# A change to a kernel

A Trainium2 kernel in Tile. Each change is traced through the code before it is run; then its result is given, and at the end why.

## The inputs

From the reference program:

~~~python
D_MODEL = 2048
BATCH = 1
SEQ = 256
DEPTH = 2
CHUNK = 64
N_MIXERS = 2
N_A = (DEPTH + N_MIXERS - 1) // N_MIXERS
N_B = DEPTH // N_MIXERS
NORM_EPS = 1e-6
SGU_BLOCK = 128
SGU_WIDTH = 2 * D_MODEL
SGU_GROUPS = 16
SGU_GROUP_DIM = SGU_WIDTH // SGU_GROUPS
MLA_HEADS = 16
Q_LORA_RANK = 448
KV_LORA_RANK = 512
QK_NOPE_DIM = 128
QK_ROPE_DIM = 64
V_HEAD_DIM = 128
MLA_WIDTH = MLA_HEADS * V_HEAD_DIM
ROPE_THETA = 10000.0
Q_BLOCK = 128
N_MIXERS_2 = 3
HEAD_DIM = 64
ROPE_DIM = HEAD_DIM // 4
ROPE_THETA_2 = 500000.0
NORM_EPS_2 = 1e-5
A_HEADS = D_MODEL // HEAD_DIM
A_KV_HEADS = A_HEADS // 8
A_GROUP = A_HEADS // A_KV_HEADS
A_WIDTH = A_HEADS * HEAD_DIM
A_KV_WIDTH = A_KV_HEADS * HEAD_DIM
A_IN = 2 * A_WIDTH + 2 * A_KV_WIDTH
A_WINDOW = 128
A_QBLOCK = 128
B_HEADS = D_MODEL // HEAD_DIM
B_KV_GROUPS = 4
B_GROUP = B_HEADS // B_KV_GROUPS
B_WIDTH = B_HEADS * HEAD_DIM
B_KV_WIDTH = B_KV_GROUPS * HEAD_DIM
B_N_BRANCH = 3
CMP_BLOCK = 32
CMP_STRIDE = 16
SLC_BLOCK = 64
def setup_inputs(seed=0):
    out = dict(first_inputs(seed))
    for name, value in second_inputs(seed + 1).items():
        if name != "x":
            out[name + "_2"] = value
    return out
def setup_inputs(seed=0):
    import zlib
    import numpy as np
    out = dict(_drawn_inputs(seed))
    spreads = {}
    factors = {'ada_b': 2.928,
     'sgu_norm_g': 5.804,
     'sgu_b_s': 4.799,
     'mla_q_norm_g': 8.0,
     'mla_kv_norm_g': 3.65,
     'norm_w_2': 8.0,
     'final_norm_w_2': 7.806,
     'a_sinks_2': 4.903,
     'b_cmp_k_pos_2': 8.0,
     'b_cmp_v_pos_2': 16.032}
    for name, (base, spread) in spreads.items():
        noise = np.random.default_rng([zlib.crc32(name.encode()), seed]).standard_normal(out[name].shape)
        drawn = base * np.exp(spread * noise) if base else spread * noise
        out[name] = __import__('jax').numpy.asarray(drawn.astype(out[name].dtype))
    for name, factor in factors.items():
        out[name] = (out[name] * factor).astype(out[name].dtype)
    return out
~~~

## The kernel

This version passes the check below. Parts that the changes do not touch are left out, as marked.

~~~python
from contextlib import ExitStack
import numpy as np
import concourse.bass as bass
import concourse.tile as tile
from concourse import mybir
F32 = mybir.dt.float32
F32R = mybir.dt.float32r
AF = mybir.ActivationFunctionType
ALU = mybir.AluOpType
AX = mybir.AxisListType.X
PSUM = bass.MemoryType.PSUM
P = 128
T = 256
# ... lines 14 to 16 left out
CST_COLS = {}
def _constants():
    parts = []
    col = 0
    def add(name, a):
        nonlocal col
        CST_COLS[name] = (col, col + a.shape[1])
        col += a.shape[1]
        parts.append(a.astype(np.float32))
    q = np.arange(P)[:, None]
    k = np.arange(P)[None, :]
    zero = np.zeros((P, P), np.float32)
    caus = np.where(k <= q, 0.0, NEG)
    add("ident", np.eye(P))
    add("band", np.where(k > q, 0.0, NEG))
    add("caus", caus)
    add("zero", zero)
    add("caus2", caus)
# ... lines 35 to 43 stand in the diff
    add("hsel", (np.arange(P)[:, None] // 16 == np.arange(8)[None, :]).astype(np.float32))
    inv2 = (np.float32(500000.0) ** (-np.arange(0, 16, 2, dtype=np.float32) / np.float32(16))).astype(np.float32)
    add("inv2", np.broadcast_to(inv2, (P, 8)))
    return np.ascontiguousarray(np.concatenate(parts, axis=1))
CST = _constants()
class Kern:
    def __init__(self, ctx, tc, aps):
# ... lines 51 to 55 left out
        self.wr = e(tc.tile_pool(name="wraw", bufs=3))
        self.wh = e(tc.tile_pool(name="whi", bufs=4))
        self.wl = e(tc.tile_pool(name="wlo", bufs=4))
        self.bp = e(tc.tile_pool(name="blk", bufs=28))
# ... lines 60 to 62 left out
        self.pa = e(tc.tile_pool(name="acc", bufs=3, space=PSUM))
        self.dp = e(tc.tile_pool(name="dram", bufs=1, space=bass.MemoryType.DRAM))
        self.last_w = None
        self.side, self.rate, self.due, self.mod, self.gp = [], 0.0, 0.0, {}, []
        self.px = e(tc.tile_pool(name="aux", bufs=5, space=PSUM))
    def blk(self, shape, dt=F32, name="b"):
        return self.bp.tile(shape, dt, tag="blk", name=name)
    def prob(self, name="p"):
        return self.pp.tile([P, 384], F32, tag="p", name=name)
    def acc(self, shape=None, name="acc"):
        return self.pa.tile(shape or [P, 512], F32, tag="acc", name=name)
    def aux(self, shape=None, name="aux"):
        return self.px.tile(shape or [P, 512], F32, tag="aux", name=name)
    def tiny(self, shape, name):
        return self.tp.tile(shape, F32, tag=name, name=name)
    def sm(self, shape, name):
        return self.sp.tile(shape, F32, tag=name, name=name)
    def setup(self):
        nc, cp, a = self.nc, self.cp, self.aps
        self.cst = cp.tile([P, CST.shape[1]], F32, name="cst")
        nc.scalar.dma_start(out=self.cst[:, 0:P], in_=a["cst"][:, 0:P])
        C = lambda n: self.cst[:, CST_COLS[n][0]:CST_COLS[n][1]]
        self.C = C
        self.ident = C("ident")
# ... lines 87 to 90 left out
        def ld(dst, src):
            nc.scalar.dma_start(out=dst, in_=src)
# ... lines 93 to 106 left out
        ps = self.aux()
        nc.tensor.transpose(ps[:, 0:104], r1[0:104, :], self.ident[0:104, 0:104])
        nc.tensor.transpose(ps[:, 104:200], r2[0:96, :], self.ident[0:96, 0:96])
# ... lines 110 to 116 left out
        self.kpos = cc[:, 104:120]
        self.vpos = cc[:, 120:136]
# ... lines 119 to 127 left out
        for j in range(4):
            self.w_dma(self.x[j], self.x_src(j))
    def w_dma(self, dst, src):
        prev = self.last_w
        if prev is None:
            self.last_w = self.nc.sync.dma_start(out=dst, in_=src)
        else:
            with self.tc.issue_after(prev.ins):
                self.last_w = self.nc.sync.dma_start(out=dst, in_=src)
    def x_src(self, j):
        return self.xd[:, j * 512:(j + 1) * 512].rearrange("(t p) n -> p t n", p=P)
    def reload_x(self, j):
        b = self.blk([P, 2, 512], F32, "xr")
        self.w_dma(b, self.x_src(j))
# ... lines 142 to 146 left out
    def hi_lo(self, hi, lo, src):
        self.nc.scalar.activation(hi, src, AF.Copy)
        self.nc.vector.tensor_tensor(lo, src, hi.bitcast(F32), op=ALU.subtract)
    def split_w(self, raw, p, kt, n):
        nc = self.nc
        parts = []
        m = kt // 2
        for b in range(2):
            s = raw[0:p, b * m * n:(b + 1) * m * n]
            hi = self.wh.tile([P, 1024], F32R, tag="h", name="whi")[0:p, 0:m * n]
            lo = self.wl.tile([P, 1024], F32R, tag="l", name="wlo")[0:p, 0:m * n]
            self.hi_lo(hi, lo, s)
            parts.append([x.rearrange("p (k n) -> p k n", k=m) for x in (hi, lo)])
        return lambda k: (parts[k // m][0][:, k % m, :], parts[k // m][1][:, k % m, :])
    def load_w(self, src):
        p, kt, n = src.shape
        raw = self.wr.tile([P, 2048], F32, tag="w", name="wraw")
        self.w_dma(raw[0:p, 0:kt * n].rearrange("p (k n) -> p k n", k=kt), src)
        return self.split_w(raw, p, kt, n)
    def mm3(self, out, lh, ll, rh, rl, start, stop):
        mm = self.nc.tensor.matmul
# ... lines 168 to 181 stand in the diff
        self.due += self.rate
        while self.due >= 1.0 and self.side:
            self.due -= 1.0
            if next(self.side[0], None) is None:
                self.side.pop(0)
        if not self.side:
            self.due = 0.0
# ... lines 189 to 194 left out
    def project(self, xT, w, c0, n, groups=None, ps=None, last=True):
        groups = range(len(xT)) if groups is None else groups
        first = ps is None
        ps = ps or [self.acc(name=f"acc{t}") for t in range(2)]
        for i, g in enumerate(groups):
            wt = self.load_w(self.wsrc(w, 4 * g, c0, n))
            self.xs_tile(ps, xT, 4 * g, wt, 4, n, first and i == 0, last and i == len(groups) - 1)
            self.tick()
        return ps
    def out_chunks(self, yT, w):
        for j in range(4):
            yield j, self.project(yT, w, j * 512, 512)
# ... lines 207 to 211 left out
    def rstd(self, out, ss, dim, eps):
        nc = self.nc
        n = ss.shape[1]
        nc.gpsimd.tensor_scalar(out, ss, 1.0 / dim, eps, op0=ALU.mult, op1=ALU.add)
        nc.gpsimd.tensor_tensor(out, out, self.mhalf[:, 0:n], op=ALU.pow)
    def sumsq(self, src, out):
        junk = self.sp.tile([P, 512], mybir.dt.bfloat16, tag="junk", name="junk")
        self.nc.scalar.activation(junk[:, 0:src.shape[1]], src, AF.Square, accum_out=out)
    def make_hT(self, src, gain, shift=None):
        return [self.hT_group(g, src, gain, shift) for g in range(KT // 4)]
    def hT_group(self, g, src, gain, shift=None):
        nc = self.nc
        if True:
            hi = self.blk([P, 4, T], F32R, "hT_hi")
            lo = self.blk([P, 4, T], F32R, "hT_lo")
            for h in range(2):
                ps = self.aux([P, 2, T])
                for kk in range(2):
                    for t in range(2):
                        nc.tensor.transpose(ps[:, kk, t * P:(t + 1) * P], src(t, 4 * g + 2 * h + kk), self.ident)
                if shift is not None:
                    tmp = self.blk([P, 2, T], F32, "hTt")
                for kk in range(2):
                    k = 4 * g + 2 * h + kk
                    gc = gain[:, k:k + 1]
                    if shift is None:
                        nc.scalar.activation(hi[:, 2 * h + kk, :], ps[:, kk, :], AF.Copy, scale=gc)
                        nc.vector.scalar_tensor_tensor(
                            lo[:, 2 * h + kk, :], ps[:, kk, :], gc, hi[:, 2 * h + kk, :].bitcast(F32),
                            op0=ALU.mult, op1=ALU.subtract)
                    else:
                        nc.vector.tensor_scalar(tmp[:, kk, :], ps[:, kk, :], gc, shift[:, k:k + 1],
                                                op0=ALU.mult, op1=ALU.add)
                if shift is not None:
                    self.hi_lo(hi[:, 2 * h:2 * h + 2, :], lo[:, 2 * h:2 * h + 2, :], tmp)
            return hi, lo
    def ada_acc(self, i, cols):
        nc, a = self.nc, self.aps
        acc = self.blk([P, 2, 512], F32, "adacc")
        for k2 in range(8):
            w = self.wr.tile([P, 2048], F32, tag="w", name="adaw")
            wv = w.rearrange("p (k s n) -> p k s n", k=2, s=2)
            for s, c0 in enumerate(cols):
                self.w_dma(wv[:, :, s, :], a["ada_w"][i, k2 * 256:(k2 + 1) * 256, c0:c0 + 512].rearrange(
                    "(k p) n -> p k n", p=P))
            for k in range(2):
                kk = 2 * k2 + k
                if kk == 0:
                    nc.scalar.activation(acc, wv[:, k], AF.Copy, scale=self.cond[:, 0:1])
                else:
                    nc.vector.scalar_tensor_tensor(acc, wv[:, k], self.cond[:, kk:kk + 1], acc,
                                                   op0=ALU.mult, op1=ALU.add)
            if k2 < 7:
                yield True
        self.acc_out = acc
# ... lines 267 to 285 left out
    def ada_gate(self, i):
        nc, a = self.nc, self.aps
        for half in range(2):
            c0 = 4096 + half * 1024
            yield from self.ada_acc(i, (c0, c0 + 512))
            gp = self.blk([P, 1024], F32, "gp")
# ... lines 292 to 329 left out
        for j, ps in self.out_chunks(yT, w):
# ... lines 331 to 343 left out
        self.gp = []
# ... lines 345 to 354 left out
    def sgu(self):
# ... lines 356 to 384 left out
        for q in range(2):
            w = self.blk([P, 8, P], F32, "wsT")
            for h in range(2):
                ps = self.aux([P, 4, P])
                for j in range(4):
                    nc.tensor.transpose(ps[:, j, :], wsv[:, 8 * q + 4 * h + j, :], self.ident)
# ... lines 391 to 394 left out
            wsT.append(w)
        stats = self.sm([P, 2, 8, 6], "bnst")
        v = []
        for j in range(8):
# ... lines 399 to 404 left out
            v.append(b)
# ... lines 406 to 408 left out
        rv = self.sm([P, 2], "vrstd")
        self.rstd(rv, mv[:, :, 1], 1.0, 1e-6)
        for j in range(8):
            gb = self.sp.tile([P, 512], F32, tag="ng", name="ng")
            nc.scalar.dma_start(out=gb, in_=a["sgu_norm_g"][0, j * 512:(j + 1) * 512].partition_broadcast(P))
            for t in range(2):
                nc.vector.scalar_tensor_tensor(v[j][:, t, :], v[j][:, t, :], mv[:, t, 0:1], gb,
                                               op0=ALU.subtract, op1=ALU.mult)
                nc.scalar.activation(v[j][:, t, :], v[j][:, t, :], AF.Copy, scale=rv[:, t:t + 1])
        u = []
        for j in range(8):
            ps = self.project(hT, win, j * 512, 512, [2, 3])
            b = part[8 + j]
            for t in range(2):
                nc.vector.tensor_tensor(b[:, t, :], ps[t], b[:, t, :], op=ALU.add)
                nc.scalar.activation(b[:, t, :], b[:, t, :], AF.Gelu)
                pm = self.aux()
                for g in range(2):
                    gg = 2 * j + g
                    s = slice(g * 256, (g + 1) * 256)
                    nc.tensor.matmul(pm[:, s], wsT[gg // 8][:, gg % 8, :], v[j][:, t, s], start=True, stop=True)
                    nc.vector.scalar_tensor_tensor(b[:, t, s], pm[:, s], self.bs[:, gg:gg + 1], b[:, t, s],
                                                   op0=ALU.add, op1=ALU.mult)
            u.append(b)
        yT = []
        for j in range(8):
            ps = self.project(hT, win, 8192 + j * 512, 512)
            zs = self.blk([P, 2, 512], F32, "zs")
            for t in range(2):
                nc.scalar.activation(zs[:, t, :], ps[t], AF.Silu)
                nc.vector.tensor_tensor(zs[:, t, :], zs[:, t, :], u[j][:, t, :], op=ALU.mult)
            yT.append(self.flip(zs))
        self.drain()
        self.side.append(self.ada_gate(0))
        self.rate = 1.0
        self.post_ada(0, yT, a["sgu_w_out"][0])
    def flip(self, src):
        nc = self.nc
        hi = self.blk([P, 4, T], F32R, "yT_hi")
        lo = self.blk([P, 4, T], F32R, "yT_lo")
        for h in range(2):
            ps = self.aux([P, 2, T])
            for kk in range(2):
                for t in range(2):
                    nc.tensor.transpose(ps[:, kk, t * P:(t + 1) * P],
                                        src[:, t, (2 * h + kk) * P:(2 * h + kk + 1) * P], self.ident)
            self.hi_lo(hi[:, 2 * h:2 * h + 2, :], lo[:, 2 * h:2 * h + 2, :], ps)
        return hi, lo
    def flip_f32(self, src):
        nc = self.nc
        res = self.blk([P, 4, T], F32, "zT")
        for h in range(2):
            ps = self.aux([P, 2, T])
            for kk in range(2):
                for t in range(2):
                    nc.tensor.transpose(ps[:, kk, t * P:(t + 1) * P], src(2 * h + kk, t), self.ident)
            nc.scalar.activation(res[:, 2 * h:2 * h + 2, :], ps, AF.Copy)
        return res
    def mla(self):
        nc, a = self.nc, self.aps
        win, wuq, wukv = a["mla_w_in"][0], a["mla_w_uq"][0], a["mla_w_ukv"][0]
        if 1 not in self.mod:
            self.side.append(self.ada_cols(1, range(4)))
            self.drain()
        xn = self.pre_ada(False)
        hT = self.make_hT(xn, *self.mod[1])
# ... lines 475 to 481 stand in the diff
            for t in range(2):
                nc.scalar.activation(ct[t][:, j * 512:(j + 1) * 512], ps[t], AF.Copy)
                if j == 0:
                    self.sumsq(ct[t][:, 0:448], ss[:, t, 0:1])
# ... lines 486 to 493 stand in the diff
        rq = self.sm([P, 2], "rq")
        rk = self.sm([P, 2], "rk")
        self.rstd(rq, sq[:, :, 0], 448, 1e-6)
        self.rstd(rk, sq[:, :, 1], 512, 1e-6)
        for t in range(2):
            nc.vector.tensor_scalar(ct[t][:, 0:448], ct[t][:, 0:448], rq[:, t:t + 1], None, op0=ALU.mult)
            nc.vector.tensor_scalar(ct[t][:, 448:960], ct[t][:, 448:960], rk[:, t:t + 1], None, op0=ALU.mult)
        lat = []
        for off, w, gc in ((0, 112, self.qg), (448, 128, self.kvg)):
            hi = self.blk([P, 4, T], F32R, "lat_hi")
            lo = self.blk([P, 4, T], F32R, "lat_lo")
            for h in range(2):
                ps = self.aux([P, 2, T])
                for kk in range(2):
                    k = 2 * h + kk
                    for t in range(2):
                        nc.tensor.transpose(ps[0:w, kk, t * P:(t + 1) * P],
                                            ct[t][:, off + k * w:off + (k + 1) * w], self.ident)
                    nc.scalar.activation(hi[0:w, k, :], ps[0:w, kk, :], AF.Copy, scale=gc[0:w, k:k + 1])
                    nc.vector.scalar_tensor_tensor(lo[0:w, k, :], ps[0:w, kk, :], gc[0:w, k:k + 1],
# ... lines 514 to 537 stand in the diff
            zs = self.blk([P, 2, 512], F32, "zs")
            for t in range(2):
                nc.scalar.activation(zs[:, t, :], ps[t], AF.Silu)
            zT.append(self.flip_f32(lambda k, t, zs=zs: zs[:, t, k * P:(k + 1) * P]))
        wq = wuq.rearrange("(k p) (h e) -> p k h e", p=112, e=192)
        wkv = wukv.rearrange("(k p) (h e) -> p k h e", p=P, e=256)
        def load_heads(src4):
            p, kt, h, e = src4.shape
            raw = self.wr.tile([P, 2048], F32, tag="w", name="wraw")
            rv = raw[0:p].rearrange("p (k h e) -> p k h e", k=kt, h=h)
# ... lines 548 to 568 stand in the diff
                ps = self.acc([P, 2, T])
                for i in range(2):
                    h = 2 * b + i
                    for k in range(4):
                        hs = slice(h * P, (h + 1) * P)
                        self.mm3(ps[:, i, :], w(k)[0][:, hs], w(k)[1][:, hs], xh[0:width, k, :],
                                 xl[0:width, k, :], k == 0, k == 3)
                self.hi_lo(dst_hi[:, 2 * b:2 * b + 2, :], dst_lo[:, 2 * b:2 * b + 2, :], ps)
        yT = []
        scale = float(192.0 ** -0.5)
# ... lines 579 to 602 stand in the diff
            v = self.blk([P, 2, 512], F32, "vv")
            for t in range(2):
                nc.scalar.activation(v[:, t, :], pv[t], AF.Copy)
            rq_ = qr[g]
            yh = self.blk([P, 4, T], F32R, "yT_hi")
# ... lines 608 to 614 stand in the diff
                ps = self.aux([P, 384], "sc")
                for t in range(2):
                    n = P * (t + 1)
# ... lines 618 to 626 stand in the diff
                                                   op0=ALU.add, op1=ALU.min, accum_out=nm[:, t:t + 1])
                    nc.scalar.activation(e, e, AF.Exp, bias=nm[:, t:t + 1], scale=-1.0, accum_out=ls[:, t:t + 1])
                nc.vector.reciprocal(ls, ls)
                self.norm_probs(pe, ls)
            def flip(h):
                pts[h] = self.flip_probs(pes.pop(h))
            def mix(h):
                hp, i = h // 2, h % 2
                if i == 0:
                    pos[hp] = self.aux([P, 2, T], "po")
                po, pT = pos[hp], pts.pop(h)
                vs = slice(h * P, (h + 1) * P)
                nc.tensor.matmul(po[:, i, :], v[:, 0, vs], pT[:, 0:256], start=True, stop=False)
                nc.tensor.matmul(po[:, i, P:T], v[:, 1, vs], pT[:, 256:384], start=False, stop=True)
                if i == 1:
                    y = self.blk([P, 2, T], F32, "y")
                    nc.vector.tensor_tensor(y, po, zT[g][:, 2 * hp:2 * hp + 2, :], op=ALU.mult)
                    self.hi_lo(yh[:, 2 * hp:2 * hp + 2, :], yl[:, 2 * hp:2 * hp + 2, :], y)
            self.pipeline(4, (0, softmax), (1, flip), (2, mix))
            yT.append((yh, yl))
        self.drain()
        self.post_ada(1, yT, a["mla_w_out"][0])
    def rope_tables(self):
        nc, a = self.nc, self.aps
        pi = self.cp.tile([P, 2], mybir.dt.int32, name="posi")
        self.w_dma(pi, a["positions_2"].rearrange("o (t p) -> p (o t)", p=P))
        pf = self.sm([P, 2], "posf")
        nc.vector.tensor_copy(pf, pi)
        ang = self.sm([P, 2, 8], "ang")
        for t in range(2):
            nc.vector.tensor_scalar(ang[:, t, :], self.C("inv2"), pf[:, t:t + 1], None, op0=ALU.mult)
        n = self.sm([P, 2, 8], "angn")
        magic = 12582912.0
        nc.vector.tensor_scalar(n, ang, 0.15915494309189535, None, op0=ALU.mult)
        nc.vector.tensor_scalar(n, n, magic, None, op0=ALU.add)
        nc.vector.tensor_scalar(n, n, magic, None, op0=ALU.subtract)
# ... lines 663 to 665 left out
        for c in (c1, c2, c3):
            nc.vector.scalar_tensor_tensor(ang, n, -c, ang, op0=ALU.mult, op1=ALU.add)
# ... lines 668 to 673 left out
        nc.vector.tensor_scalar(sh, ang, two_pi / 4, None, op0=ALU.add)
        nc.vector.tensor_scalar(wrap, sh, two_pi / 2, -two_pi, op0=ALU.is_gt, op1=ALU.mult)
        nc.vector.tensor_tensor(sh, sh, wrap, op=ALU.add)
        for dst, src in ((self.sin2, ang), (self.cos2, sh)):
            nc.vector.tensor_scalar(src, src, pi_lo, -pi_lo, op0=ALU.min, op1=ALU.max)
            nc.scalar.activation(dst, src, AF.Sin)
    def rope2(self, v, t):
        nc = self.nc
        v = v.rearrange("p h r d -> p (h r) d")
        n = v.shape[1]
        cb = self.cos2[:, t, :][:, None, :].to_broadcast([P, n, 8])
        sb = self.sin2[:, t, :][:, None, :].to_broadcast([P, n, 8])
        x1, x2 = v[:, :, 0:8], v[:, :, 8:16]
        w = self.blk([P, 4, 16, 8], F32, "rope2")[:, :, 0:n, :]
        nc.vector.tensor_tensor(w[:, 0], x1, cb, op=ALU.mult)
        nc.vector.tensor_tensor(w[:, 1], x2, sb, op=ALU.mult)
        nc.vector.tensor_tensor(w[:, 2], x2, cb, op=ALU.mult)
        nc.vector.tensor_tensor(w[:, 3], x1, sb, op=ALU.mult)
        nc.vector.tensor_tensor(x1, w[:, 0], w[:, 1], op=ALU.subtract)
        nc.vector.tensor_tensor(x2, w[:, 2], w[:, 3], op=ALU.add)
    def residual(self, i, yT, w):
# ... lines 695 to 697 left out
        for j, ps in self.out_chunks(yT, w):
# ... lines 699 to 701 left out
            x.append(b)
# ... lines 703 to 707 left out
    def norm_probs(self, pe, r):
        self.nc.vector.tensor_scalar(pe[:, 0:P], pe[:, 0:P], r[:, 0:1], None, op0=ALU.mult)
        self.nc.scalar.activation(pe[:, P:384], pe[:, P:384], AF.Copy, scale=r[:, 1:2])
    def evac(self, ps, r, n=512, func=AF.Copy, name="tok"):
# ... lines 712 to 715 left out
    def evac_dup(self, ps, r, off, n, name="dup"):
        res = []
        for t in range(2):
            b = self.blk([P, n, 2, 64], F32, name)
            src = ps[t][:, off:off + 64 * n].rearrange("p (h d) -> p h d", d=64)[:, :, None, :].to_broadcast(
                [P, n, 2, 64])
# ... lines 722 to 740 stand in the diff
        lo = self.blk([P, 4, T], F32R, "q_lo")
        for b in range(2):
            ps = self.aux([P, 2, T])
            for i in range(2):
                h = h0 + 2 * b + i
                for t in range(2):
                    nc.tensor.transpose(ps[:, i, t * P:(t + 1) * P], q[t][:, h].rearrange("p r d -> p (r d)"),
                                        self.ident)
            self.hi_lo(hi[:, 2 * b:2 * b + 2, :], lo[:, 2 * b:2 * b + 2, :], ps)
        return hi, lo
    def scores(self, out, q, h, t, keys):
        ts = slice(t * P, (t + 1) * P)
        self.nc.tensor.matmul(out, q[0][:, h, ts], keys, start=True, stop=False)
        self.nc.tensor.matmul(out, q[1][:, h, ts], keys, start=False, stop=True)
# ... lines 755 to 767 stand in the diff
    def layer_a(self):
        nc, a = self.nc, self.aps
        win = a["a_w_in_2"][0]
        hT = self.make_hT(self.x_blk, self.normw[0])
        r = [self.x_rstd(t, 1e-5) for t in range(2)]
        nsink = self.cp.tile([P, 32], F32, name="nsink")
        self.w_dma(nsink, a["a_sinks_2"][0].partition_broadcast(P))
        sink = self.cp.tile([P, 32], F32, name="sink")
        nc.vector.tensor_copy(sink, nsink)
        nc.vector.tensor_scalar(nsink, nsink, -1.0, None, op0=ALU.mult)
        ps = self.project(hT, win, 2048, 512)
        kd = self.evac_dup(ps, r, 0, 4)
        vz = self.blk([P, 2, 256], F32, "vz")
        self.values(vz, ps, r, 256)
# ... lines 782 to 788 stand in the diff
            zT.append(self.flip_f32(lambda k, t, zs=zs: zs[:, t, k * P:(k + 1) * P]))
        yT = []
        scale = 0.125
        for g in range(4):
            q = self.evac_dup(self.project(hT, win, g * 512, 512), r, 0, 8)
# ... lines 794 to 797 left out
            qd, pes, pts, pos = {}, {}, {}, {}
            def softmax(h):
# ... lines 800 to 802 left out
                pe = pes[h] = self.prob("pexp")
# ... lines 804 to 806 left out
                ps = self.aux([P, 384], "sc")
                for t in range(2):
# ... lines 809 to 811 left out
                    self.scores(o, qd[h // 4], h % 4, t, k2[:, g, 0:n])
# ... lines 813 to 821 left out
            def flip(h):
                pts[h] = self.flip_probs(pes.pop(h))
            def mix(h):
# ... lines 825 to 827 left out
                if hp == 0:
                    pos[h4] = self.aux([P, 2, T], "po")
                po = pos[h4]
                gs = slice(64 * g, 64 * g + 64)
                for b in range(2):
                    for i in range(2):
                        nc.tensor.matmul(po[64 * i:64 * i + 64, hp, b * P:T], vz[:, b, gs],
                                         pts[h - 1 + i][:, 256 * b:256 + P * b], start=(b == 0), stop=(b == 1))
                if hp == 1:
                    y = self.blk([P, 2, T], F32, "y")
                    nc.vector.tensor_tensor(y, po, zT[g][:, 2 * h4:2 * h4 + 2, :], op=ALU.mult)
                    self.hi_lo(yh[:, 2 * h4:2 * h4 + 2, :], yl[:, 2 * h4:2 * h4 + 2, :], y)
            self.pipeline(8, (0, softmax), (1, flip), (2, mix))
            yT.append((yh, yl))
        self.residual(2, yT, a["a_w_out_2"][0])
    def compress(self, kd, pos, w1, w2, out_cb):
        nc = self.nc
        kT = self.blk([P, 4, T], F32, "kcT")
        for gp in range(2):
            ps = self.aux([P, 2, T])
            for i in range(2):
                g = 2 * gp + i
                for t in range(2):
                    nc.tensor.transpose(ps[:, i, t * P:(t + 1) * P], kd[t][:, g].rearrange("p r d -> p (r d)"),
                                        self.ident)
            nc.scalar.activation(kT[0:64, 2 * gp:2 * gp + 2, :], ps[0:64], AF.Copy)
            nc.scalar.activation(kT[64:128, 2 * gp:2 * gp + 2, 0:255], ps[64:128, :, 1:256], AF.Copy)
        S = self.blk([P, 16, 60], F32, "cS")
        for lp in range(16):
            nc.vector.tensor_scalar(S[:, lp, :].rearrange("p (g c) -> p g c", g=4),
                                    kT[:, :, 2 * lp:2 * lp + 225:16], pos[:, lp:lp + 1], None, op0=ALU.add)
# ... lines 859 to 864 stand in the diff
            for k in range(8):
                lp = 8 * half + k
# ... lines 867 to 872 stand in the diff
            nc.tensor.transpose(pt[:, k, :], hid[0:60, k * P:(k + 1) * P], self.ident[0:60, 0:60])
        for k in range(2):
            i = nc.vector.tensor_copy(hT[:, k, :, :, 0:15], pt[:, k, :].rearrange("p (g c) -> p g c", g=4)[
                :, :, None, :].to_broadcast([P, 4, 8, 15]))
            with self.tc.issue_after(i.ins):
                nc.vector.memset(hT[:, k, :, :, 15:16], 0.0)
        w2t = self.blk([P, 2, 2, 64], F32, "cw2")
# ... lines 880 to 885 stand in the diff
        hT = self.make_hT(self.x_blk, self.normw[1])
        r = [self.x_rstd(t, 1e-5) for t in range(2)]
        scale = 0.125
        ka = self.cp.tile([P, 4, 272], F32R, name="ka")
        zc = [self.blk([P, 8, P], F32, "zc") for _ in range(2)]
        ps = self.project(hT, win, 2048, 512)
        kcd = self.evac_dup(ps, r, 0, 4)
        vcd = self.evac_dup(ps, r, 256, 4)
        def kcmp(hTt, w2t):
            ps = self.aux([P, 64])
# ... lines 896 to 899 left out
            nc.scalar.activation(d, pv, AF.Copy)
            nc.vector.tensor_tensor(d[64:128], pv[64:128], d[64:128].bitcast(F32), op=ALU.subtract)
        def vcmp(hTt, w2t):
            for g in range(4):
                ps = self.aux([P, 64])
                for k in range(2):
                    nc.tensor.matmul(ps, hTt[:, k, g].rearrange("p h c -> p (h c)"), w2t[:, k, 0],
                                     start=(k == 0), stop=(k == 1))
# ... lines 908 to 913 stand in the diff
            ps = self.project(hT, win, c0, 512)
            kd = self.evac_dup(ps, r, 0, 4)
            vals.append(self.blk([P, 2, 256], F32, "vz"))
# ... lines 917 to 926 stand in the diff
        for n in (430, 430, 428, 428, 428):
            ps = self.project(hT, win, 3584 + done, n)
            for t in range(2):
                lo = done
                if lo == 0:
                    nc.scalar.activation(gates[:, t].rearrange("p b h -> p (b h)"), ps[t][:, 0:96], AF.Sigmoid,
                                         scale=r[t])
                    lo = 96
                while lo < done + n:
                    zlo = lo - 96
                    half = zlo // 1024
                    hi = min(done + n, 96 + (half + 1) * 1024)
# ... lines 939 to 944 stand in the diff
        yT = []
        for g in range(4):
            q = self.evac_dup(self.project(hT, win, g * 512, 512), r, 0, 8)
            for t in range(2):
# ... lines 949 to 954 left out
            qd, pes, pts, pos = {}, {}, {}, {}
            def softmax(h):
# ... lines 957 to 959 left out
                pe2 = pes[h] = [self.prob("pes"), self.prob("pew")]
                nm = self.tiny([P, 2, 2], "nmb")
                ls = self.tiny([P, 2, 2], "lsb")
                s0 = self.aux([P, 272], "sc0")
                for t in range(2):
                    n = P * (t + 1)
                    c0 = CST_COLS["zero"][0] if t else CST_COLS["caus"][0]
                    sa = s0[:, 0:144] if t == 0 else self.aux([P, 272], "sca")
                    self.scores(sa, qd[h // 4], h % 4, t, ka[:, g, 0:16 + n])
                    sb = s0[:, 144:272] if t == 0 else self.aux([P, T], "scb")
                    self.scores(sb, qd[h // 4], h % 4, t, kb[:, g, 0:n])
                    nc.vector.tensor_tensor_reduce(
                        cm[:, t, h, :], sa[:, 0:16], self.C("cmp")[:, t * 16:t * 16 + 16], -scale, 3.0e38,
                        op0=ALU.add, op1=ALU.min, accum_out=nmc[:, t, h:h + 1])
                    for w, (pe, s) in enumerate(zip(pe2, (sa[:, 16:16 + n], sb[:, 0:n]))):
# ... lines 975 to 977 left out
                        nc.scalar.activation(e, e, AF.Exp, bias=nm[:, w, t:t + 1], scale=-1.0,
                                             accum_out=ls[:, w, t:t + 1])
                nc.vector.reciprocal(ls, ls)
                nc.vector.tensor_tensor(ls, ls, gates[:, :, 1:3, H].rearrange("p t b -> p b t"), op=ALU.mult)
# ... lines 982 to 988 stand in the diff
                h4, hp = h // 4, h // 2 % 2
                if hp == 0:
                    pos[h4] = self.aux([P, 2, T], "po")
                po = pos[h4]
                gs = slice(64 * g, 64 * g + 64)
                for w, vv in enumerate((vs, vw)):
                    for b in range(2):
                        for i in range(2):
                            nc.tensor.matmul(po[64 * i:64 * i + 64, hp, b * P:T], vv[:, b, gs],
                                             pts[h - 1 + i][w][:, 256 * b:256 + P * b],
                                             start=(hp == 0 and w == 0 and b == 0),
                                             stop=(hp == 1 and w == 1 and b == 1))
                if hp == 1:
                    o = ob[h4] = self.blk([P, 2, T], F32, "ob")
                    nc.scalar.activation(o, po, AF.Copy)
# ... lines 1004 to 1006 left out
            nc.vector.scalar_tensor_tensor(fin, nmc, 1.0e28, nmc, op0=ALU.is_lt, op1=ALU.mult)
            nc.vector.tensor_tensor(cm, fin[:, :, :, None].to_broadcast([P, 2, 8, 16]), cm, op=ALU.subtract)
# ... lines 1009 to 1012 left out
            nc.vector.tensor_tensor(lc, lc, gates[:, :, 0, 8 * g:8 * g + 8], op=ALU.mult)
            nc.vector.tensor_tensor(cm, cm, lc[:, :, :, None].to_broadcast([P, 2, 8, 16]), op=ALU.mult)
            pt = self.aux([P, T], "ptc")
            for t in range(2):
                nc.tensor.transpose(pt[:, t * P:(t + 1) * P], cm[:, t].rearrange("p h c -> p (h c)"), self.ident)
            cT = self.blk([P, T], F32, "cT")
            nc.scalar.activation(cT, pt, AF.Copy)
            for h4 in range(2):
                po = self.aux([P, 2, T], "poc")
# ... lines 1022 to 1026 left out
                nc.vector.tensor_tensor(y, y, zT[g][:, 2 * h4:2 * h4 + 2, :], op=ALU.mult)
                self.hi_lo(yh[:, 2 * h4:2 * h4 + 2, :], yl[:, 2 * h4:2 * h4 + 2, :], y)
            yT.append((yh, yl))
        self.residual(None, yT, a["b_w_out_2"][0])
    def final(self):
        nc, a = self.nc, self.aps
        fw = []
        for h in range(2):
            b = self.blk([P, 1024], F32, "fw")
            self.w_dma(b, a["final_norm_w_2"][h * 1024:(h + 1) * 1024].partition_broadcast(P))
            fw.append(b)
        r = [self.x_rstd(t, 1e-5) for t in range(2)]
        for t in range(2):
            for j in range(4):
                x = self.x[j][:, t]
                nc.vector.scalar_tensor_tensor(x, x, r[t], fw[j // 2][:, (j % 2) * 512:(j % 2 + 1) * 512],
                                               op0=ALU.mult, op1=ALU.mult)
# ... lines 1044 to 1048 left out
def body(tc, layers=(0, 1, 2, 3), last=True, **aps):
    with ExitStack() as ctx:
# ... lines 1051 to 1062 left out
        if last:
# ... lines 1064 to 1066 left out
_INS = [
    "x", "c", "ada_w", "ada_b", "pre_g", "post_g", "sgu_w_in", "sgu_norm_g", "sgu_w_s", "sgu_b_s", "sgu_w_out",
    "mla_w_in", "mla_q_norm_g", "mla_kv_norm_g", "mla_w_uq", "mla_w_ukv", "mla_w_out", "positions_2", "norm_w_2",
    "final_norm_w_2", "a_w_in_2", "a_sinks_2", "a_w_out_2", "b_w_in_2", "b_cmp_k_pos_2", "b_cmp_k_w1_2",
    "b_cmp_k_w2_2", "b_cmp_v_pos_2", "b_cmp_v_w1_2", "b_cmp_v_w2_2", "b_w_out_2",
]
def kernel(**inputs):
# ... lines 1074 to 1077 left out
    for name in _INS + ["cst"]:
        arr = CST if name == "cst" else np.ascontiguousarray(inputs[name])
# ... lines 1080 to 1087 left out
~~~

## The check

Each version is built for the chip and then run in the instruction-level simulator with its race detector on. The run must end, and the outputs must be finite and agree with the reference within bounds. A version can fail by a data race, a semaphore race, a deadlock, NaN or inf, wrong values, a read of memory that it has not written, or a refusal by the build. The simulator fills memory that was never written with NaN and refuses most reads of bytes that still belong to an earlier tile. Tile gives a tile its slot at its first write; tiles of one tag take their slots in the order in which the code first writes them, while other ready work may be reordered; a deadlock over slots is found when the kernel is built.

## Change 1, to the kernel above

~~~diff
--- before.py
+++ after.py
@@ -35,9 +35,10 @@
     add("zero2", zero)
     add("chunk", np.where(k // 64 <= q // 64, 0.0, NEG))
     inv = (np.float32(10000.0) ** (-np.arange(0, 64, 2, dtype=np.float32) / np.float32(64))).astype(np.float32)
-    ang = (np.arange(T, dtype=np.float32)[None, :] * np.tile(inv, 4)[:, None]).astype(np.float32)
-    add("cos", np.cos(ang.astype(np.float64)))
-    add("sin", np.sin(ang.astype(np.float64)))
+    pos = np.arange(T, dtype=np.float32).reshape(2, P).T
+    ang = (pos[:, :, None] * np.tile(inv, 2)).astype(np.float32).astype(np.float64).reshape(P, P)
+    add("cos", np.cos(ang))
+    add("sin", np.sin(ang))
     c = np.arange(16)[None, :]
     add("cmp", np.concatenate(
         [np.where((c < 15) & (16 * c + 31 <= q + P * t), 0.0, NEG) for t in range(2)], axis=1))
@@ -168,14 +169,14 @@
         mm(out, lh, rh, start=start, stop=False)
         mm(out, lh, rl, start=False, stop=False)
         mm(out, ll, rh, start=False, stop=stop)
-    def xs_tile(self, ps, xT, k0, w, nk, n, first, last):
+    def xs_tile(self, ps, xT, k0, w, nk, n, first, last, p=P):
         for t in range(2):
             s = slice(t * P, (t + 1) * P)
             for k in range(nk):
                 wh, wl = w(k)
                 xh, xl = xT[(k0 + k) // 4]
                 kk = (k0 + k) % 4
-                self.mm3(ps[t][:, 0:n], xh[:, kk, s], xl[:, kk, s], wh, wl, first and k == 0, last and k == nk - 1)
+                self.mm3(ps[t][:, 0:n], xh[0:p, kk, s], xl[0:p, kk, s], wh, wl, first and k == 0, last and k == nk - 1)
     def wsrc(self, w, k0, c0, n, nk=4):
         return w[k0 * P:(k0 + nk) * P, c0:c0 + n].rearrange("(k p) n -> p k n", p=P)
     def tick(self):
@@ -475,7 +476,6 @@
         self.side.append(self.ada_gate(1))
         self.rate = 0.6
         ct = [self.blk([P, 1024], F32, f"ct{t}") for t in range(2)]
-        krd = self.blk([P, 2, 2, 4, 32], F32, "krd")
         ss = self.sm([P, 2, 3], "css")
         for j in range(2):
             ps = self.project(hT, win, j * 512, 512)
@@ -486,8 +486,6 @@
                     self.sumsq(ct[t][:, 448:512], ss[:, t, 1:2])
                 else:
                     self.sumsq(ct[t][:, 512:960], ss[:, t, 2:3])
-                    nc.scalar.activation(krd[:, t], ps[t][:, 448:512].rearrange("p (h e) -> p h e", h=2)[
-                        :, :, None, :].to_broadcast([P, 2, 4, 32]), AF.Copy)
         sq = self.sm([P, 2, 2], "css2")
         nc.vector.tensor_copy(sq[:, :, 0], ss[:, :, 0])
         nc.vector.tensor_tensor(sq[:, :, 1], ss[:, :, 1], ss[:, :, 2], op=ALU.add)
@@ -514,24 +512,23 @@
                                                    hi[0:w, k, :].bitcast(F32), op0=ALU.mult, op1=ALU.subtract)
             lat.append((hi, lo))
         (qh, ql), (kh, kl) = lat
-        cos, sin = self.C("cos"), self.C("sin")
-        cosb = cos[:, None, :].to_broadcast([P, 2, T])
-        sinb = sin[:, None, :].to_broadcast([P, 2, T])
-        def rope(ps):
-            r = self.blk([P, 4, T], F32, "rope")
-            s = self.blk([P, 4, T], F32R, "rope_s")
-            nc.vector.tensor_tensor(r[:, 0:2, :], ps, cosb, op=ALU.mult)
-            nc.vector.tensor_tensor(r[:, 2:4, :], ps, sinb, op=ALU.mult)
-            nc.vector.tensor_tensor(r[:, 0, :], r[:, 0, :], r[:, 3, :], op=ALU.subtract)
-            nc.vector.tensor_tensor(r[:, 1, :], r[:, 1, :], r[:, 2, :], op=ALU.add)
-            self.hi_lo(s[:, 0:2, :], s[:, 2:4, :], r[:, 0:2, :])
-            return s
-        ps = self.aux([P, 2, T])
-        for t in range(2):
-            for h in range(2):
-                nc.tensor.transpose(ps[:, h, t * P:(t + 1) * P], krd[:, t, h].rearrange("p r e -> p (r e)"),
-                                    self.ident)
-        kr = rope(ps)
+        tabs = [self.C(n).rearrange("p (t e) -> p t e", t=2) for n in ("cos", "sin")]
+        def rope(src, t):
+            n = src.shape[1]
+            w = self.blk([P, 2, n, 64], F32, "rope")
+            o = self.blk([P, n, 2, 64], F32, "roped")
+            for i in range(2):
+                nc.vector.tensor_tensor(w[:, i], src, tabs[i][:, t][:, None, :].to_broadcast([P, n, 64]), op=ALU.mult)
+            nc.vector.tensor_tensor(o[:, :, 0, 0:32], w[:, 0, :, 0:32], w[:, 1, :, 32:64], op=ALU.subtract)
+            nc.vector.tensor_tensor(o[:, :, 0, 32:64], w[:, 0, :, 32:64], w[:, 1, :, 0:32], op=ALU.add)
+            nc.scalar.activation(o[:, :, 1, :], o[:, :, 0, :], AF.Copy)
+            return o
+        krd = [rope(ct[t][:, 960:1024].rearrange("p (h e) -> p h e", h=1), t) for t in range(2)]
+        ps = self.aux([P, T])
+        for t in range(2):
+            nc.tensor.transpose(ps[:, t * P:(t + 1) * P], krd[t].rearrange("p h r e -> p (h r e)"), self.ident)
+        kr = self.blk([P, 2, T], F32R, "kr")
+        self.hi_lo(kr[:, 0], kr[:, 1], ps)
         zT = []
         for j in range(4):
             ps = self.project(hT, win, 1024 + j * 512, 512)
@@ -548,21 +545,6 @@
             for k in range(kt):
                 self.w_dma(rv[:, k], src4[:, k])
             return self.split_w(raw, p, kt, h * e)
-        def load_halves(src4):
-            raw = self.wr.tile([P, 2048], F32, tag="w", name="wraw")
-            rv = raw[0:112].rearrange("p (k h e) -> p k h e", k=4, h=8)
-            for k in range(4):
-                self.w_dma(rv[:, k], src4[:, k])
-            parts = []
-            for b in range(2):
-                hi = self.wh.tile([P, 1024], F32R, tag="h", name="whi")
-                lo = self.wl.tile([P, 1024], F32R, tag="l", name="wlo")
-                hv, lv = [m[0:112].rearrange("p (k a h e) -> p k a h e", k=2, a=2, h=8) for m in (hi, lo)]
-                for k in range(2):
-                    self.hi_lo(hv[:, k].rearrange("p a h e -> p h a e"), lv[:, k].rearrange("p a h e -> p h a e"),
-                               rv[:, 2 * b + k].rearrange("p h (a e) -> p h a e", a=2))
-                parts.append((hv, lv))
-            return parts
         def feat(w, x, width, dst_hi, dst_lo):
             xh, xl = x
             for b in range(2):
@@ -579,24 +561,24 @@
         qr = {}
         for g in range(4):
             if g % 2 == 0:
-                w = load_halves(wq[:, :, 4 * g:4 * g + 8, 128:192])
+                w = load_heads(wq[:, :, 4 * g:4 * g + 8, 128:192])
+                pq = [self.acc(name=f"acc{t}") for t in range(2)]
+                self.xs_tile(pq, [(qh, ql)], 0, w, 4, 512, True, True, 112)
+                self.tick()
+                rd = [rope(pq[t].rearrange("p (h e) -> p h e", h=8), t) for t in range(2)]
                 for gg in range(2):
-                    ps = self.acc([P, 2, T])
-                    for half in range(2):
-                        sel = lambda i, k: w[k // 2][i][:, k % 2, half, 4 * gg:4 * gg + 4, :].rearrange(
-                            "p h e -> p (h e)")
-                        for k in range(4):
-                            self.mm3(ps[:, half, :], sel(0, k), sel(1, k), qh[0:112, k, :], ql[0:112, k, :],
-                                     k == 0, k == 3)
-                    qr[g + gg] = rope(ps)
+                    qr[g + gg] = self.blk([P, 4, T], F32R, "qr")
+                    self.stack([m[:, 4 * gg:4 * gg + 4] for m in rd], qr[g + gg])
             w = load_heads(wq[:, :, 4 * g:4 * g + 4, 0:128])
             qnh = self.blk([P, 4, T], F32R, "qn_hi")
             qnl = self.blk([P, 4, T], F32R, "qn_lo")
             feat(w, (qh, ql), 112, qnh, qnl)
+            self.tick()
             w = load_heads(wkv[:, :, 4 * g:4 * g + 4, 0:128])
             knh = self.blk([P, 4, T], F32R, "kn_hi")
             knl = self.blk([P, 4, T], F32R, "kn_lo")
             feat(w, (kh, kl), 128, knh, knl)
+            self.tick()
             w = load_heads(wkv[:, :, 4 * g:4 * g + 4, 128:256])
             pv = [self.acc(name=f"acc{t}") for t in range(2)]
             self.xs_tile(pv, [(kh, kl)], 0, w, 4, 512, True, True)
@@ -608,7 +590,6 @@
             yl = self.blk([P, 4, T], F32R, "yT_lo")
             pes, pts, pos = {}, {}, {}
             def softmax(h):
-                rs = slice(32 * h, 32 * h + 32)
                 pe = pes[h] = self.prob("pexp")
                 nm = self.tiny([P, 2], "nm")
                 ls = self.tiny([P, 2], "ls")
@@ -618,9 +599,8 @@
                     ts = slice(t * P, (t + 1) * P)
                     o = ps[:, t * P:t * P + n]
                     self.mm3(o, qnh[:, h, ts], qnl[:, h, ts], knh[:, h, 0:n], knl[:, h, 0:n], True, False)
-                    for half in range(2):
-                        self.mm3(o, rq_[rs, half, ts], rq_[rs, 2 + half, ts], kr[rs, half, 0:n],
-                                 kr[rs, 2 + half, 0:n], False, half == 1)
+                    for i in range(2):
+                        nc.tensor.matmul(o, rq_[:, h, ts], kr[:, i, 0:n], start=False, stop=(i == 1))
                     e = pe[:, t * P:t * P + n]
                     c0 = CST_COLS["zero2"][0] if t else CST_COLS["chunk"][0]
                     nc.vector.tensor_tensor_reduce(e, o, self.cst[:, c0:c0 + n], -scale, 3.0e38,
@@ -722,19 +702,17 @@
             self.nc.scalar.activation(b, src, AF.Copy, scale=r[t])
             res.append(b)
         return res
-    def dup_keys(self, kd, dst_of):
+    def stack(self, kd, dst):
         nc = self.nc
         for gp in range(2):
             ps = self.aux([P, 2, T])
             for i in range(2):
-                g = 2 * gp + i
                 for t in range(2):
-                    nc.tensor.transpose(ps[:, i, t * P:(t + 1) * P], kd[t][:, g].rearrange("p r d -> p (r d)"),
-                                        self.ident)
-            for i in range(2):
-                d = dst_of(2 * gp + i)
-                nc.scalar.activation(d, ps[:, i, :], AF.Copy)
-                nc.vector.tensor_tensor(d[64:128], ps[64:128, i, :], d[64:128].bitcast(F32), op=ALU.subtract)
+                    nc.tensor.transpose(ps[:, i, t * P:(t + 1) * P],
+                                        kd[t][:, 2 * gp + i].rearrange("p r d -> p (r d)"), self.ident)
+            d = dst[:, 2 * gp:2 * gp + 2, :]
+            nc.scalar.activation(d, ps, AF.Copy)
+            nc.vector.tensor_tensor(d[64:128], ps[64:128], d[64:128].bitcast(F32), op=ALU.subtract)
     def dup_queries(self, q, h0):
         nc = self.nc
         hi = self.blk([P, 4, T], F32R, "q_hi")
@@ -755,13 +733,16 @@
     def values(self, dst, ps, r, off):
         for t in range(2):
             self.nc.scalar.activation(dst[:, t, :], ps[t][:, off:off + 256], AF.Copy, scale=r[t])
-    def flip_probs(self, pe):
+    def flip_probs(self, pe, dve=False):
         nc = self.nc
         pt = self.aux([P, 384], "pt")
         for b in range(3):
             nc.tensor.transpose(pt[:, b * P:(b + 1) * P], pe[:, b * P:(b + 1) * P], self.ident)
         pT = self.prob("pT")
-        nc.scalar.activation(pT, pt, AF.Copy)
+        if dve:
+            nc.vector.tensor_copy(pT, pt)
+        else:
+            nc.scalar.activation(pT, pt, AF.Copy)
         return pT
     def x_blk(self, t, k):
         return self.x[k // 4][:, t, (k % 4) * P:(k % 4 + 1) * P]
@@ -782,7 +763,7 @@
         for t in range(2):
             self.rope2(kd[t], t)
         k2 = self.blk([P, 4, T], F32R, "k2")
-        self.dup_keys(kd, lambda g: k2[:, g, :])
+        self.stack(kd, k2)
         zT = []
         for j in range(4):
             zs = self.evac(self.project(hT, win, 2560 + j * 512, 512), r, func=AF.Silu, name="zs")
@@ -859,6 +840,7 @@
         Sh = self.blk([P, 16, 60], F32R, "cSh")
         Sl = self.blk([P, 16, 60], F32R, "cSl")
         self.hi_lo(Sh, Sl, S)
+        yield
         ps = self.acc([P, 256])
         for half in range(2):
             wt = self.load_w(w1[half * 1024:(half + 1) * 1024, :].rearrange("(k p) n -> p k n", p=P))
@@ -867,6 +849,7 @@
                 self.mm3(ps[0:60, :], Sh[:, lp, :], Sl[:, lp, :], *wt(k), lp == 0, lp == 15)
         hid = self.blk([P, 256], F32, "chid")
         nc.scalar.activation(hid[0:60, :], ps[0:60, :], AF.Gelu_apprx_tanh)
+        yield
         hT = self.blk([P, 2, 4, 8, 16], F32, "chT")
         pt = self.aux([P, 2, 60])
         for k in range(2):
@@ -880,6 +863,7 @@
         for dup in range(2):
             self.w_dma(w2t[:, :, dup, :], w2.rearrange("(k p) n -> p k n", p=P))
         out_cb(hT, w2t)
+        yield
     def layer_b(self):
         nc, a = self.nc, self.aps
         win = a["b_w_in_2"][0]
@@ -908,6 +892,10 @@
                 for h in range(8):
                     nc.vector.tensor_scalar(zc[g // 2][:, 4 * (g % 2) + h // 2, 64 * (h % 2):64 * (h % 2) + 64], ps,
                                             self.C("hsel")[:, h:h + 1], None, op0=ALU.mult)
+        mlps = [self.compress(kcd, self.kpos, a["b_cmp_k_w1_2"][0], a["b_cmp_k_w2_2"][0], kcmp),
+                self.compress(vcd, self.vpos, a["b_cmp_v_w1_2"][0], a["b_cmp_v_w2_2"][0], vcmp)]
+        for m in mlps:
+            next(m)
         kb = self.blk([P, 4, T], F32R, "kb")
         vals = []
         for c0, dst in ((2560, ka[:, :, 16:272]), (3072, kb)):
@@ -917,10 +905,10 @@
             self.values(vals[-1], ps, r, 256)
             for t in range(2):
                 self.rope2(kd[t], t)
-            self.dup_keys(kd, lambda g, dst=dst: dst[:, g, :])
+            self.stack(kd, dst)
         vs, vw = vals
-        self.compress(kcd, self.kpos, a["b_cmp_k_w1_2"][0], a["b_cmp_k_w2_2"][0], kcmp)
-        self.compress(vcd, self.vpos, a["b_cmp_v_w1_2"][0], a["b_cmp_v_w2_2"][0], vcmp)
+        for m in mlps:
+            next(m)
         gates = self.cp.tile([P, 2, 3, 32], F32, name="gates")
         zs = [self.blk([P, 1024], F32, f"zs{i}") for i in range(4)]
         done = 0
@@ -939,6 +927,9 @@
                     nc.scalar.activation(zs[2 * t + half][:, zlo - half * 1024:hi - 96 - half * 1024],
                                          ps[t][:, lo - done:hi - done], AF.Silu, scale=r[t])
                     lo = hi
+            if done == 0:
+                for m in mlps:
+                    next(m)
             done += n
         zT = [self.flip_f32(lambda k, t, j=j: zs[2 * t + j // 2][:, (j % 2) * 512 + k * P:(j % 2) * 512 + (k + 1) * P])
               for j in range(4)]
@@ -982,7 +973,7 @@
                 for w, pe in enumerate(pe2):
                     self.norm_probs(pe, ls[:, w, :])
             def flip(h):
-                pts[h] = [self.flip_probs(pe) for pe in pes.pop(h)]
+                pts[h] = [self.flip_probs(pe, w == 1) for w, pe in enumerate(pes.pop(h))]
             def mix(h):
                 if h % 2 == 0:
                     return
~~~

### Trace

1. The hunks in order.
 - `_constants`: "cos" and "sin" shrink from 256 to 128 columns, with tokens on partitions.
 - `xs_tile`: new `p`, slicing the stationary rows.
 - `mla`: `krd` and its duplicating copy are removed. `rope` is rewritten in token layout ("blk" tiles), with a new `kr`. `load_halves` is removed, the query rope goes through `load_heads`, `xs_tile` and `stack`, and three `tick()` calls are added. The rope scores become two matmuls.
 - `dup_keys` becomes `stack`, with its callers in `layer_a` and `layer_b`.
 - `flip_probs`: a `dve` branch.
 - `compress` becomes a generator with three yields; `layer_b` advances it at three places.

2. Tables. `pos = np.arange(T)...reshape(2, P).T` gives pos[p, t] = 128t + p. Multiplied by `np.tile(inv, 2)` (64 values) this is [128, 2, 64], reshaped to column 64t + e. `self.C(n).rearrange("p (t e) -> p t e", t=2)` reads it back the same way. The product stays float32 before the float64 cast, as it was. Offsets come from `CST_COLS`, and "zero2" still stands directly before "chunk", so `self.cst[:, c0:c0 + n]` with n=256 still reads zeros and then chunk. The DMA of the rest of `cst` is among left-out lines 87 to 106; no printed line uses a fixed column beyond `0:P`.

3. Key source. `krd` now reads `ct[t][:, 960:1024]`. Who writes it? At j=1, `ct[t][:, j * 512:(j + 1) * 512]` receives all 512 columns, including 960..1023. Does the later normalisation scale it? `ct[t][:, 448:960]` stops before it. The raw rope part is intact.

4. Rotation. For e<32, `o` gets w0[e] - w1[e+32] = x1·cos - x2·sin. For e≥32 it gets w0[e] + w1[e-32] = x2·cos + x1·sin. cos[e] = cos[e+32] because inv is tiled, so this matches the removed rope. For n=8, `w` is [P,2,8,64] = 4096 bytes and `o` is [P,8,2,64] = 4096 bytes, equal to the existing [P,4,T] blocks. For n=1 they are smaller. The query `src` is in PSUM and the table in SBUF, so each VectorE instruction has one PSUM input. The Trainium skill allows at most one (PSUM page). The last ACT copy fills `o[:, :, 1, :]`, so all 128 features of a head are written before the transpose.

5. `kr`. `ps` [P, T] receives two transposes, at columns 0:128 and 128:256. Rows 0..63 and 64..127 are both the key. `hi_lo(kr[:, 0], kr[:, 1], ps)` writes both planes completely.

6. Query path at g=0, middle and last. `load_heads(wq[:, :, 0:8, 128:192])` has p=112, kt=4, h=8, e=64: 4·8·64 = 2048 fills raw exactly. `split_w` with m=2, n=512 fills 1024 columns per half. Do unwritten rows 112..127 of `lat_hi` enter a matmul? The call passes 112 as `p`, giving `xh[0:p, kk, s]`, and the weights are sliced `[0:p, ...]`. Both are the written rows. `xT[(0+k)//4]` is entry 0 for k=0..3. Output is 512 fp32, one bank per token half. Two accs are live and the pool has 3; `rope` reads them at once. At g=2 the heads are 8..15, and at g=1 and g=3 nothing is recomputed; `qr[1]` and `qr[3]` were filled by gg=1.

7. `stack` on `m[:, 4 * gg:4 * gg + 4]`: shape [P,4,2,64], and gp=0,1 with i=0,1 covers heads 0..3. The ACT copy writes all 128 rows of `d`, then VectorE overwrites rows 64..127 with ps - hi. Could VectorE read the PSUM bank while ACT does? It also reads `d[64:128]`, which ACT writes, so the dependency orders it behind ACT. Its PSUM and SBUF inputs and its output all start at partition 64. For `ka[:, :, 16:272]` the slice is [P,2,256] and keeps columns 0:16 untouched.

8. Scores. Rows 0..63 of `rq_` hold q_hi and rows 64..127 q_lo. Against `kr[:, 0]` the sum over 128 rows is q_hi·k_hi + q_lo·k_hi; against `kr[:, 1]` it adds both with k_lo. That is the full product. `mm3(..., True, False)` opens the group and `stop=(i == 1)` ends it. The t=0 group is finished before the t=1 start clears bits in that bank, so nothing is lost. `rs` has no remaining user in the printed lines.

9. "blk" slots in `mla`, 28. While `kr` is made: hT 8, ct 2, lat 4, krd 2, rope scratch 1, kr 1, plus about 3 for the gate: 21. At g=0 with the rope pair: lat 4, kr 1, zT 4, gate at most 3, rd 2, w 2, qr 2: at most 18. At g=3: lat 4, kr 1, zT 1, yT 6, qr 1, qn/kn 4, v 1, yh/yl 2, y 2, gate at most 3: at most 25. The old `kr` and `qr` also held one block each, so the late peak does not grow.

10. Extra ticks. The 24 project ticks at rate 0.6 advance about 14 of roughly 16 gate steps; now the remainder runs in g=0 instead of in `drain()`. Can a tick strand a "w" tile? Each call stands after the preceding `load_heads` raw was split, and `ada_acc` consumes its raw before yielding. Held blocks become two gp instead of adacc and one gp. The contents are unchanged.

11. `compress` as a generator. The first `next` runs to Sh/Sl; the second to hid; the third through `out_cb` to the final `yield`, so no StopIteration arises. The acc is allocated after the first yield and read by the Gelu before the second, so none is held across a yield. `kcmp` and `vcmp` are defined before `mlps`, and `ka` and `zc` exist.

12. Is the third advance reached and early enough? n=430 with `done == 0` comes before `done += n`, so it runs exactly once. `ka[:, :, 0:16]` and `zc` are first read in the g loop printed after it.

13. Slots in `layer_b`. Sh/Sl of both hold 4 blocks across the two key projections, replacing kcd and vcd's 4. At the third advance: hT 8, kb 1, values 2, hid 2, zs 2 (halves 0 only, since zlo reaches 334), chT 1 or 2, w2t 1 or 2, zc 2: at most 21. Four more would still fit if the x blocks are there. `zc` takes slots at its first write, now after two zs writes. Does the `w2t` DMA wait on anything later in the sync chain? It is issued behind the previous sync DMA and takes its slot behind the tag's earlier first writes, all earlier in the code, and the count leaves some slots, so likely no cycle forms.

14. `zc` coverage: for g=0..3 and h=0..7, index `4 * (g % 2) + h // 2` spans 0..7 and both 64-column halves, so later reads find it written. This is unaltered by the move.

15. `flip_probs(pe, w == 1)`: VectorE copies 384 fp32 from PSUM to SBUF, all written by three transposes. The engine may read PSUM, and values are the same copy.

16. Weighing: no fault was found. The riskiest new access is the 112-row query matmul beside unwritten rows 112..127 of the latent tiles, closed by `xh[0:p, kk, s]` with p=112; next is the staged `compress`, closed by the final `yield` and the single `done == 0` advance. Residual doubt lies in the left-out constant loading and exact slot counts. The forecast is a pass.

Verdict before the run: it passes the check (chance of passing: 88 in 100).

### Result

The version passed the check.

## Why change 1 passed

A near version deadlocked:

~~~text
DeadlockException: Deadlock detected!
Tile whi_13062 (needed by I-13064, InstActivation from kernel.py::149) is waiting for a slot of tag 'h' of pool 'whi' (bufs=4); all of that tag's slots are held by whi_12994, whi_12998, whi_13028, whi_13032.
Tile acc1_12991 (needed by I-13014, InstMatmult from kernel.py::169) is waiting for a slot of tag 'acc' of pool 'acc' (bufs=3); all of that tag's slots are held by acc0_12990, acc_12847, acc_12916.
If the tiles on a line above must be live at the same time, raise bufs= for their tag or give some of them another tag.
  line 1075, in kernel: with tile.TileContext(nc) as tc:
~~~

From that version to this one:

~~~diff
--- before.py
+++ after.py
@@ -848,7 +848,7 @@
                 lp = 8 * half + k
                 self.mm3(ps[0:60, :], Sh[:, lp, :], Sl[:, lp, :], *wt(k), lp == 0, lp == 15)
-        yield
         hid = self.blk([P, 256], F32, "chid")
         nc.scalar.activation(hid[0:60, :], ps[0:60, :], AF.Gelu_apprx_tanh)
+        yield
         hT = self.blk([P, 2, 4, 8, 16], F32, "chT")
         pt = self.aux([P, 2, 60])
~~~

The easiest place to break was a tile of tag "acc" held across a `yield` of `compress`. That tag has three slots (`bufs=3`), and each `project` takes two of them, `acc0` and `acc1`. Both generators in `mlps` are advanced to the second yield before the first gates `project`.

In the passing version, `nc.scalar.activation(hid[0:60, :], ps[0:60, :], AF.Gelu_apprx_tanh)` stands before that yield, so each `ps` has had its last reader by then and no acc stays held.

The near version yields before the Gelu. Its message shows the result: `acc1_12991` waits while `acc_12847` and `acc_12916` (by their name and number, the two `compress` accumulators) and `acc0_12990` hold all three slots. Four are needed.

The Gelu cannot likely run ahead. Its output `hid` shares tag "blk" with `zs`, and tiles of one tag are first written in code order; `zs` is first written from the stuck projection. The `whi_13062` line follows: without `acc1`, the projection's matmuls cannot finish with the four weight tiles, so `acc0` does not complete either.

The deciding rule comes from the check's slot order, the pool size in the code and the message.

The trace in hindsight. The forecast was right. Step 11 decided it: the acc is "read by the Gelu before the second" yield, "so none is held across a yield". It did not count the slots: 2 + 2 = 4 against 3 in the near version. Recounted: step 9's sums of 21, 18 and 25, step 10's 24 ticks giving 14, and step 13's 21. 

Step 10's "roughly 16 gate steps" and its claim about `drain()` rest on left-out lines, as do step 2's constant loading and parts of the slot totals in steps 9 and 13. The pass settles that the build found no slot deadlock and that the tables gave acceptable values. Nothing was run on a chip.

To carry over. When a helper becomes a generator that is interleaved with other projections, check at every `yield` which PSUM tiles still await their last reader, and add those of all live generators to what the work between the yields needs against `bufs`.
